# A change to a kernel

A Trainium2 kernel in raw Bass. Each change is traced through the code before it is run; then its result is given, and at the end why.

## The inputs

From the reference program:

~~~python
D_MODEL = 1024
BATCH = 1
SEQ = 1024
DEPTH = 1
DEC_BATCH = 8
DEC_SEQ = 8
PAST_LEN = 256
PAGE_SIZE = 128
BRANCH_W = D_MODEL // 2
GLA_H = 4
GLA_DK = BRANCH_W // (2 * GLA_H)
GLA_DV = BRANCH_W // GLA_H
GLA_LR = 16
GLA_TAU = 16.0
GLA_CHUNK = 64
FOX_HD = 64
FOX_H = BRANCH_W // FOX_HD
FOX_QBLK = 128
CONV_D = BRANCH_W
CONV_W = 3
N_BRANCH = 3
N_EXPERTS = 16
N_GROUPS = 4
EXP_PER_GROUP = N_EXPERTS // N_GROUPS
TOP_K = 2
D_EXPERT = D_MODEL // 4
LN_EPS = 1e-5
DEEPNORM_ALPHA = (2 * DEPTH) ** 0.25
DEEPNORM_BETA = (8 * DEPTH) ** -0.25
IN_SPLITS = (
    ('gla_q', GLA_H * GLA_DK), ('gla_k', GLA_H * GLA_DK), ('gla_v', GLA_H * GLA_DV),
    ('gla_a', GLA_LR), ('gla_r', GLA_H * GLA_DV),
    ('fox_q', FOX_H * FOX_HD), ('fox_k', FOX_H * FOX_HD), ('fox_v', FOX_H * FOX_HD),
    ('fox_f', FOX_H),
    ('conv_b', CONV_D), ('conv_c', CONV_D), ('conv_h', CONV_D),
    ('gate', N_BRANCH * D_MODEL),
)
D_IN = sum(n for _, n in IN_SPLITS)
~~~

The reference program's inputs, by name, type and shape:

~~~text
x_prompt: float32 [1, 1024, 1024]
x_sample: float32 [8, 8, 1024]
cache_fox_k: float32 [1, 20, 128, 8, 64]
cache_fox_v: float32 [1, 20, 128, 8, 64]
cache_fox_logf: float32 [1, 20, 128, 8]
state_gla: float32 [1, 8, 4, 64, 128]
state_conv: float32 [1, 8, 2, 512]
page_table: int32 [8, 2]
w_in: float32 [1, 1024, 7704]
w_gla_a2: float32 [1, 16, 256]
b_gla_a: float32 [1, 256]
gla_norm_g: float32 [1, 512]
b_fox_f: float32 [1, 8]
conv_w: float32 [1, 3, 512]
w_branch: float32 [1, 3, 512, 1024]
w_out: float32 [1, 1024, 1024]
ln1_g: float32 [1, 1024]
ln1_b: float32 [1, 1024]
w_router: float32 [1024, 16]
b_router: float32 [16]
w_e_gate: float32 [1, 16, 1024, 256]
w_e_up: float32 [1, 16, 1024, 256]
w_e_down: float32 [1, 16, 256, 1024]
ln2_g: float32 [1, 1024]
ln2_b: float32 [1, 1024]
~~~

## The kernel

This version passes the check below. Parts that the changes do not touch are left out, as marked.

~~~python
from contextlib import ExitStack
import concourse.bass as bass
import numpy as np
from concourse import mybir
F32 = mybir.dt.float32
F32R = mybir.dt.float32r
I32 = mybir.dt.int32
U32 = mybir.dt.uint32
BF16 = mybir.dt.bfloat16
ALU = mybir.AluOpType
ACT = mybir.ActivationFunctionType
X = mybir.AxisListType.X
D = 1024
KC = D // 128
SEQ = 1024
DB, DT = 8, 8
TOK = SEQ + DB * DT
BW = 512
H_GLA, DK, DV = 4, 64, 128
LR = 16
H_FOX, HD = 8, 64
CHUNK = 64
PAGE = 128
NPAGE = 2
# ... lines 25 to 33 left out
BIG = 1.0e30
class Chain:
    def __init__(self, eng, sem, start=0):
        self.eng, self.sem, self.n = eng, sem, start
# ... lines 38 to 44 left out
    last = [n for n in nums if n + 1 not in nums]
# ... lines 46 to 56 left out
SLAB = 3 * KC * 128
# ... lines 58 to 69 left out
def stage_front(nc, sh):
# ... lines 71 to 112 left out
    with ExitStack() as ctx:
        def sb(name, shape, dt=F32):
            return ctx.enter_context(nc.sbuf_tensor("fr_" + name, shape, dt))
        def sem(name):
            return sh.sem("fr_" + name)
# ... lines 118 to 120 left out
        S = sh.slab_raw[:, RW * W1:RW * W1 + 4 * 2 * DV].rearrange("p (b n) -> p b n", b=4)
# ... lines 122 to 127 left out
        T = sb("T", [128, 3, TOK])
        sg = T[:, 0, 0:768].rearrange("p (b n) -> p b n", b=2)
        rows = T[0:19, 1, 0:BW]
        late = T[:, 1:3, :].rearrange("p a n -> p (a n)")
# ... lines 132 to 134 left out
        z, logf, a = kend[0:H_FOX, :], y[0:H_FOX, :], u[0:H_FOX, 0:TOK]
# ... lines 136 to 138 left out
        qz = sb("qz", [128, 9 * 64])
# ... lines 140 to 164 left out
        POOL_DONE = 8 + 3 + 3 + 5
        sh.front = Shared()
        sh.front.x_in = x_in
        sh.front.units, sh.front.chunks, sh.front.bank2 = (unit_mm, len(units)), (ol_ready, len(chunk)), (b2_free, len(bank2))
        sh.front.unit_free = [(unit_free[i], len(range(i, len(units), 2))) for i in range(2)]
        sh.front.o_st = [(o_st[r], 32 * (len(chunk) // RO)) for r in range(RO)]
        sh.front.gla_st, sh.front.c_st, sh.front.s0_new, sh.front.o_out = (gla_st, 16 * 8), (c_st, 32), (s0_new, 8), (o_out, 2 * NT)
# ... lines 172 to 332 left out
            def transpose_rows():
                eng.wait_ge(c_in, 96)
                eng.wait_ge(x_tail, 2 * NT)
                for c in range(4):
                    mm = eng.transpose(sh.ps[:, 2, 32 * c:32 * c + 19], rows[:, 128 * c:128 * c + 128], sh.ident[0:19, 0:19])
                mm.then_inc(b2_mm, 1)
# ... lines 339 to 814 left out
            def normalise(p):
                eng.wait_ge(o_out, NT * (p + 1))
                eng.tensor_scalar(ss[:, :], ss[:, :], 1.0 / DV, EPS, ALU.mult, ALU.add).then_inc(ss_ready, 1)
                eng.wait_ge(root_ready, p + 1)
                ch(eng.reciprocal(rstd[:, :], ss[:, :]))
                ov = v[:, p].rearrange("p t (h n) -> p (t h) n", h=2)
                eng.tensor_tensor(ov[:, 0:16], ov[:, 0:16], rstd[:, 0:16].unsqueeze(2).broadcast_to([128, 16, DV]), ALU.mult)
                eng.tensor_tensor(ov[0:64, 16:18], ov[0:64, 16:18], rstd[0:64, 16:18].unsqueeze(2).broadcast_to([64, 2, DV]),
                                  ALU.mult).then_inc(on_ready, 1)
# ... lines 824 to 906 left out
def stage_fox(nc, sh):
# ... lines 908 to 911 left out
    with ExitStack() as ctx:
        def sb(name, shape, dt=F32):
            return ctx.enter_context(nc.sbuf_tensor("fx_" + name, shape, dt))
        def sem(name):
            return sh.sem("fx_" + name)
# ... lines 917 to 925 left out
        P, PT = sb("P", [128, 3, SEQ]), sb("PT", [128, 2, 8, 128])
# ... lines 927 to 940 left out
        sh.fox = Shared()
        sh.fox.pv_done, sh.fox.oT_lo, sh.fox.v_st, sh.fox.k_st = (
            (pv_done, 2 * NQ), (oT_lo, NQ), (v_st, 32), (k_st, 32 * 4))
        sh.fox.o_st = [(o_st[i], 32 * (NQ // 2)) for i in range(2)]
# ... lines 945 to 959 left out
        def last(table, Q, h=None):
# ... lines 961 to 965 left out
        def s_bank(Q, h, c):
            return 1 + 2 * (s_no[Q, c] % 2) + h
# ... lines 968 to 1024 left out
        def _(eng):
# ... lines 1026 to 1075 left out
            def transpose_keys(p, g):
                C = k_chunk[p, g]
                eng.wait_ge(unit_free, kq_unit(p, 0, g) + 1)
                if C >= 2:
                    eng.wait_ge(pt_out, C - 1)
                for i in range(3):
                    m = 128 if 3 * g + i < 8 else 64
                    mm = eng.transpose(sh.ps[0:m, 5 + C % 2, 128 * i:128 * i + 128],
                                       kT[:, g % 2, 128 * i:128 * i + m], sh.ident[:, :])
                mm.then_inc(p_tr, 1)
            def scores(Q):
                p, qt = divmod(Q, 8)
                eng.wait_ge(tails, 6 * p + 3 + (qt // 3 if Q else 2) + 1)
                at = slice(128 * qt, 128 * qt + 128)
# ... lines 1090 to 1105 left out
            def transpose_probs(Q, h):
                I = 2 * Q + h
                eng.wait_ge(p_ready, I + 1)
                for c in range(n_chunk(Q)):
                    C = chunk_no[Q, h, c]
                    if C >= 2:
                        eng.wait_ge(pt_out, C - 1)
                    for t in range(4 * c, min(4 * c + 4, Q % 8 + 1)):
                        mm = eng.transpose(sh.ps[:, 5 + C % 2, 128 * (t % 4):128 * (t % 4) + 128],
                                           P[:, I % 3, 128 * t:128 * t + 128], sh.ident[:, :])
                    mm.then_inc(p_tr, 1)
            def weigh_values(Q):
                p, qt = divmod(Q, 8)
                if Q >= 1:
                    eng.wait_ge(oT_lo, Q)
                eng.wait_ge(pt_out, last(chunk_no, Q, 1) + 1)
                for t in range(qt + 1):
                    for h in range(2):
                        mm = eng.matmul(oT[64 * h:64 * h + 64, :], v[:, t, 64 * (2 * p + h):64 * (2 * p + h) + 64],
                                        PT[:, h, t, :], start=(t == 0), stop=(t == qt), skip_group_check=True)
                        if t == qt:
                            mm.then_inc(pv_done, 1)
# ... lines 1128 to 1150 left out
        def _(eng):
# ... lines 1152 to 1172 left out
            def place_keys(p, g):
                n = kq_unit(p, 0, g)
                t0, tn = GROUPS[g]
                pn = min(tn, SEQ - t0)
                raw = copy_out(p, 0, g)
                if p >= 2:
                    eng.wait_ge(s_mm, last(s_no, 8 * (p - 2) + 7) + 1)
                eng.wait_ge(unit_free, n + 1)
                eng.activation(kh[:, p % 2, t0:t0 + pn], raw[:, 0:pn], ACT.Copy).then_inc(k_head, 1)
                if g == 2:
                    eng.activation(sh.kTs[:, p, :], raw[:, pn:tn], ACT.Copy)
# ... lines 1184 to 1221 left out
            def exponent(Q, h):
                I, kn = 2 * Q + h, 128 * (Q % 8 + 1)
                eng.wait_ge(s_out, last(out_no, Q, h) + 1)
                eng.activation(P[:, I % 3, 0:kn], P[:, I % 3, 0:kn], ACT.Exp, scale=-1.0,
                               bias=low[:, I % 4, n_chunk(Q) - 1:n_chunk(Q)],
                               accum_out=rsum[:, Q % 4, h:h + 1]).then_inc(exp_done, 1)
            def place_probs(Q, h):
                if Q >= 1:
                    eng.wait_ge(pv_done, 2 * (Q - 1) + h + 1)
                for c in range(n_chunk(Q)):
                    C = chunk_no[Q, h, c]
                    eng.wait_ge(p_tr, C + 1)
                    nt = min(4, Q % 8 + 1 - 4 * c)
                    eng.activation(PT[:, h, 4 * c:4 * c + nt, :].rearrange("p t n -> p (t n)"),
                                   sh.ps[:, 5 + C % 2, 0:128 * nt], ACT.Copy).then_inc(pt_out, 1)
# ... lines 1237 to 1291 left out
        def _(eng):
# ... lines 1293 to 1328 left out
            def normalise(Q, h):
                I, kn = 2 * Q + h, 128 * (Q % 8 + 1)
                eng.wait_ge(exp_done, I + 1)
                ch(eng.reciprocal(rinv[:, I % 4:I % 4 + 1], rsum[:, Q % 4, h:h + 1]))
                eng.tensor_scalar(P[:, I % 3, 0:kn], P[:, I % 3, 0:kn], rinv[:, I % 4:I % 4 + 1], None,
                                  ALU.mult).then_inc(p_ready, 1)
# ... lines 1335 to 1388 left out
def head_gates(sh, eng, n):
    raw, hi, _lo = weight_views(sh, 2, 12)
    ks = gate_part(n)
    eng.wait_ge(sh.g_loaded, 32 * (n + 1) if n < 8 else 256 + 64 * (n - 7))
    eng.activation(hi[:, n % 2, :, ks], raw[:, :, ks], ACT.Copy, scale=gate_scale(n)).then_inc(sh.g_head, 1)
# ... lines 1394 to 1397 left out
    eng.scalar_tensor_tensor(out=lo[:, n % 2, :, ks], in0=raw[:, :, ks], scalar=gate_scale(n), in1=f32(hi[:, n % 2, :, ks]),
                             op0=ALU.mult, op1=ALU.subtract).then_inc(sh.g_split, 1)
# ... lines 1400 to 1415 left out
def m_count(t, part=1):
    return t + 1 + 3 * part
def out_m_heads(sh, eng, t, ks=slice(0, KC)):
    at = slice(128 * t, min(128 * t + 128, TOK))
    eng.activation(sh.xh[:, ks, at], sh.m[:, ks, at], ACT.Copy).then_inc(sh.m_head, 1)
def out_m_tails(sh, eng, t, ks=slice(0, KC), part=1):
    at = slice(128 * t, min(128 * t + 128, TOK))
    eng.wait_ge(sh.m_head, m_count(t, part))
    eng.tensor_tensor(sh.xl[:, ks, at], sh.m[:, ks, at], f32(sh.xh[:, ks, at]), ALU.subtract).then_inc(sh.m_tail, 1)
def stage_gates(nc, sh):
    UJ = 24
    NP = DB * NPAGE
    R = 2 * DB * DT
    PAST = NPAGE * PAGE
# ... lines 1430 to 1435 stand in the diff
        def sem(name):
# ... lines 1437 to 1463 stand in the diff
        sh.gates = Shared()
# ... lines 1465 to 1482 stand in the diff
        def _(eng):
            ch = Chain(eng, pool_s)
            ch(eng.memset(after[:, :], 1.0))
# ... lines 1486 to 1506 stand in the diff
                if i == 10:
                    eng.wait_ge(k_tr, 11)
                n = page(eng, i)
# ... lines 1510 to 1516 stand in the diff
                if i >= RK:
                    eng.wait_ge(k_tr, i - RK + 1)
                n = page(eng, i)
                eng.dma_start(kp(i), sh.cache_fox_k[0, bass.ds(n, 1)].rearrange("o s h d -> (o s) (h d)")
# ... lines 1521 to 1527 stand in the diff
                    eng.dma_start(f32(dst[:, :, :]), src[j].rearrange("(k p) n -> p k n", p=128)).then_inc(o_in, 16)
            eng.wait_ge(*sh.fox.v_st)
            eng.wait_ge(*sh.fox.pv_done)
            for i in range(NP):
                n = load_page(i)
# ... lines 1533 to 1539 stand in the diff
            eng.wait_ge(pv_mm, 4)
            load_branch(0)
            eng.wait_ge(oT_lo, 2)
            for dst, src in ((sh.oT_hi, soh), (sh.oT_lo, sol)):
                eng.dma_start(dst[1, :, SEQ:TOK].rearrange("(c p) n -> p c n", p=128), f32(src[:, :, :])).then_inc(stored, 16)
            for n in range(5, 9):
                load_gates(sh, eng, n)
            eng.wait_ge(stored, 32)
# ... lines 1548 to 1551 left out
                for s in range(2, 5 if j == 1 else 4):
                    load_gates(sh, eng, 4 * j + 4 + s)
# ... lines 1554 to 1561 stand in the diff
                u, part = divmod(n, 4)
                if part == 0:
# ... lines 1564 to 1569 left out
                    if u == 7:
                        eng.wait_ge(*sh.fox.oT_lo)
                    if u >= 8:
                        eng.wait_ge(sg_ready, u - 1)
                mm = gate_quarter(sh, eng, sh.ps[:, gate_bank(0, u), :], u, part)
                if part == 3:
                    mm.then_inc(gate_mm, 1)
            def gate_pieces(a, b):
                for n in range(a, b):
                    gate_piece(n)
            def transpose_keys(i):
                eng.wait_ge(k_in[i % RK], 16 * (i // RK + 1))
                if i >= 2:
                    eng.wait_ge(k_out, i - 1)
                for p in range(4):
# ... lines 1585 to 1652 stand in the diff
                    v = 3 * (2 * s + c) + g
                    if j > 0 or v >= 4:
# ... lines 1655 to 1666 left out
            def branch(j, s, c):
                if s == 0 and c == 0:
# ... lines 1669 to 1707 stand in the diff
                    branch(0, s, c)
            eng.wait_ge(oT_lo, 2)
# ... lines 1710 to 1718 left out
        def _(eng):
            def first_gate(u):
# ... lines 1721 to 1775 stand in the diff
                for p in range(4):
                    mm = eng.activation(soh[r, p, :].rearrange("p (b t) -> p b t", b=DB), o[r, p, :, h, :], ACT.Copy)
                mm.then_inc(oT_hi, 1)
            first_gate(20)
            first_gate(21)
            head_gates(sh, eng, 4)
            first_gate(22)
            first_gate(23)
            eng.wait_ge(stored, 32)
            head_gates(sh, eng, 5)
# ... lines 1786 to 1788 left out
            for j in (1, 2):
                for s in range(4):
# ... lines 1791 to 1798 left out
                    elif s == 2:
                        eng.wait_ge(br_mm, UJ * j + 6 * s + 6)
                        eng.wait_ge(sh.pre_in, 16)
                        eng.activation(sh.slab_hi[:, 0:SLAB], sh.slab_raw[:, :], ACT.Copy).then_inc(sh.pre_head, 1)
# ... lines 1803 to 1808 left out
        @block.vector
        def _(eng):
# ... lines 1811 to 1839 stand in the diff
                eng.wait_ge(br_mm, v + 1)
                eng.scalar_tensor_tensor(out=sh.m[:, fb, t0:t0 + tn], in0=sh.m[:, fb, t0:t0 + tn], scalar=1.0,
                                         in1=sh.ps[:, branch_bank(v), 0:tn], op0=ALU.add, op1=ALU.mult).then_inc(m_done, 1)
            def accumulate(j, v):
                fb, (t0, tn) = v // 3, GROUPS[v % 3]
# ... lines 1845 to 1849 left out
                eng.tensor_tensor(sh.m[:, fb, t0:t0 + tn], sh.m[:, fb, t0:t0 + tn], sg[:, v % 4, 0:tn],
                                  ALU.add).then_inc(m_done, 1)
            ch(eng.memset(qbd[:, :, :, :, :], 0.0))
            for h in range(2):
# ... lines 1854 to 1887 stand in the diff
                r = slice(64 * h, 64 * h + 64)
                for p in range(4):
                    last = eng.tensor_tensor(sol[r, p, :].rearrange("p (b t) -> p b t", b=DB), o[r, p, :, h, :],
                                             f32(soh[r, p, :]).rearrange("p (b t) -> p b t", b=DB), ALU.subtract)
                last.then_inc(oT_lo, 1)
# ... lines 1893 to 1931 left out
    ch(eng.reduce_max(best, value, axis=X))
    if n == 1:
        ch(eng.scalar_tensor_tensor(out=out, in0=value, scalar=best, in1=desc, op0=ALU.is_equal, op1=ALU.mult))
# ... lines 1935 to 1939 left out
def pick_two(sh, eng, ch, c, ts):
# ... lines 1941 to 1944 left out
    at = 0
# ... lines 1946 to 1954 left out
    ch(eng.scalar_tensor_tensor(out=pm, in0=sh.oh1[:, ts, :], scalar=-4.0, in1=pm, op0=ALU.mult, op1=ALU.add))
    first_max(sh, eng, ch, c, ts, pm, sh.v2[:, ts], sh.oh2[:, ts, :], NE)
def stage_out(nc, sh):
    TB = 3
    with ExitStack() as ctx:
        def sb(name, shape, dt=F32):
            return ctx.enter_context(nc.sbuf_tensor("wo_" + name, shape, dt))
        def sem(name):
            return sh.sem("wo_" + name)
        w_raw = sb("w_raw", [128, KC - TB, D])
        KS = 2 * SLAB // D
        part = [t[:, :].rearrange("p (k n) -> p k n", k=KS) for t in (sh.slab_hi, sh.slab_lo)]
# ... lines 1967 to 1984 left out
        sh.early.desc = sb("desc", [128, NE])
        stored = [sh.dma_sem(f"wo_stored{i}") for i in range(TB)]
        sh.rows_stored = [(stored[i], stores_done(NT // TB, i)) for i in range(TB)]
# ... lines 1988 to 2098 left out
        def _(eng):
# ... lines 2100 to 2111 left out
            def exponent(i, ts):
                eng.wait_ge(exp_in, i + 1)
                eng.activation(sh.early.e[:, ts, :], sh.early.e[:, ts, :], ACT.Exp).then_inc(exp_out, 1)
# ... lines 2115 to 2146 left out
        def _(eng):
# ... lines 2148 to 2192 left out
            def normalise(t):
# ... lines 2194 to 2238 left out
NTILE = (2 * TOK - NE) // 128 + NE
WC = 2048
RGU, RDN, RX, RY = 3, 2, 4, 2
def routing(nc, sh, ctx, mo):
    def sb(name, shape, dt=F32):
        return ctx.enter_context(nc.sbuf_tensor("rt_" + name, shape, dt))
    def sem(name):
        return ctx.enter_context(nc.semaphore("rt_" + name))
# ... lines 2247 to 2250 left out
    last = slice(NT - 1, NT)
# ... lines 2252 to 2259 left out
    base = sb("base", [128, NE, NT])
    before_, ones = sb("before", [128, 128]), sb("ones", [128, 128])
# ... lines 2262 to 2268 left out
    late = mo.y[:, :, :].rearrange("p a n -> p (a n)")
    in_blk = late[:, 0:N2 * NTILE].rearrange("p (s n) -> p s n", s=N2)
    found, own = sb("found", [128, NTILE], I32), sb("own", [128, 1])
    (pool_s, dve_s, act_s, exp_in, oh_ready, r_mm, slots_ready, slots_mm) = (sem(n) for n in (
        "pool", "dve", "act", "exp_in", "oh_ready", "r_mm", "slots_ready", "slots_mm"))
    quarters = [slice(0, 5), slice(5, NT), slice(NT, NT + 5), slice(NT + 5, 2 * NT)]
    POOL_DONE = 14
# ... lines 2276 to 2298 left out
        def exponent(eng):
            eng.wait_ge(exp_in, 1)
            eng.activation(c8.e[:, last, :], c8.e[:, last, :], ACT.Exp).then_inc(act_s, 1)
# ... lines 2302 to 2384 left out
def stage_experts(nc, sh):
    with ExitStack() as ctx:
        def sb(name, shape, dt=F32):
            return ctx.enter_context(nc.sbuf_tensor("mo_" + name, shape, dt))
        def sem(name):
            return ctx.enter_context(nc.semaphore("mo_" + name))
# ... lines 2391 to 2402 left out
        mo.eid, mo.after = sb("eid", [128, 1], I32), sb("after", [1, NE], I32)
# ... lines 2404 to 2688 left out
        def _(eng):
# ... lines 2690 to 2757 left out
            def normalise(t):
                c = slice(t, t + 1)
                eng.wait_ge(mean_ready, t + 1)
                eng.wait_ge(t_in[t], 16)
                ch(eng.scalar_tensor_tensor(out=y[:, t % 2, :], in0=total(t), scalar=negmean[:, c], in1=gb,
                                            op0=ALU.add, op1=ALU.mult))
                eng.wait_ge(std_ready, t + 1)
                ch(eng.reciprocal(rstd[:, c], std[:, c]))
                eng.scalar_tensor_tensor(out=total(t), in0=y[:, t % 2, :], scalar=rstd[:, c], in1=bb,
                                         op0=ALU.mult, op1=ALU.add).then_inc(o_ready, 1)
# ... lines 2768 to 2773 left out
def build(nc, ins, outs, upto=99):
    sh = Shared()
    sh.x_prompt = ins["x_prompt"]
    sh.x_sample = ins["x_sample"]
    sh.cache_fox_k = ins["cache_fox_k"]
    sh.cache_fox_v = ins["cache_fox_v"]
    sh.cache_fox_logf = ins["cache_fox_logf"]
    sh.state_gla = ins["state_gla"]
    sh.state_conv = ins["state_conv"]
    sh.page_table = ins["page_table"]
    sh.w_in = ins["w_in"]
    sh.w_gla_a2 = ins["w_gla_a2"]
    sh.b_gla_a = ins["b_gla_a"]
    sh.gla_norm_g = ins["gla_norm_g"]
    sh.b_fox_f = ins["b_fox_f"]
    sh.conv_w = ins["conv_w"]
    sh.w_branch = ins["w_branch"]
    sh.w_out = ins["w_out"]
    sh.ln1_g = ins["ln1_g"]
    sh.ln1_b = ins["ln1_b"]
    sh.w_router = ins["w_router"]
    sh.b_router = ins["b_router"]
    sh.w_e_gate = ins["w_e_gate"]
    sh.w_e_up = ins["w_e_up"]
    sh.w_e_down = ins["w_e_down"]
    sh.ln2_g = ins["ln2_g"]
    sh.ln2_b = ins["ln2_b"]
    sh.y_prompt = outs["y_prompt"]
    sh.y_sample = outs["y_sample"]
    sh.prompt_fox_k = outs["prompt_fox_k"]
    sh.prompt_fox_v = outs["prompt_fox_v"]
    sh.prompt_fox_logf = outs["prompt_fox_logf"]
    sh.prompt_gla = outs["prompt_gla"]
    sh.prompt_conv = outs["prompt_conv"]
    sh.sample_fox_k = outs["sample_fox_k"]
    sh.sample_fox_v = outs["sample_fox_v"]
    sh.sample_fox_logf = outs["sample_fox_logf"]
    sh.sample_gla = outs["sample_gla"]
    sh.sample_conv = outs["sample_conv"]
    sh.oT_hi = nc.dram_tensor("oT_hi", [3, BW, TOK], F32, kind="Internal").ap()
    sh.oT_lo = nc.dram_tensor("oT_lo", [3, BW, TOK], F32, kind="Internal").ap()
    sh.x1_dram = nc.dram_tensor("x1_dram", [128 + TOK, D], F32, kind="Internal").ap()
    sh.acc_dram = nc.dram_tensor("acc_dram", [128 + TOK, D], F32, kind="Internal").ap()
    sh.c_dram = nc.dram_tensor("c_dram", [4, H_FOX, TOK], F32, kind="Internal").ap()
    with ExitStack() as ctx:
        def sb(name, shape, dt=F32):
            return ctx.enter_context(nc.sbuf_tensor(name, shape, dt))
        sems, used = ctx.enter_context(ExitStack()), []
        def sem(name):
            used.append(sems.enter_context(nc.semaphore(name)))
            return used[-1]
        sh.sem = sem
        sh.dma_sem = lambda name: ctx.enter_context(nc.semaphore(name))
        sh.ps = ctx.enter_context(nc.psum_tensor("ps", [128, 8, 512], F32))
        sh.ident = sb("ident", [128, 128])
        sh.fox_w_in = [sem("fox_w_in0"), sem("fox_w_in1")]
        sh.fox_head, sh.fox_tail = sem("fox_head"), sem("fox_tail")
        sh.gate_mm, sh.sg_ready = sem("gate_mm"), sem("sg_ready")
        sh.half_head, sh.half_tail = sem("half_head"), sem("half_tail")
        sh.g_loaded, sh.g_head, sh.g_split = sem("g_loaded"), sem("g_head"), sem("g_split")
        sh.pre_in, sh.pre_head, sh.pre_tail = sem("pre_in"), sem("pre_head"), sem("pre_tail")
        sh.m_head, sh.m_tail = sem("m_head"), sem("m_tail")
        sh.lg = sb("lg", [128, NT, NE])
        sh.oh1, sh.oh2 = sh.ps[:, 0, 0:NT * NE].rearrange("p (t e) -> p t e", e=NE), sh.lg
        sh.v1, sh.v2 = (sh.ps[:, 0, NT * (NE + i):NT * (NE + i) + NT] for i in range(2))
# ... lines 2839 to 2844 stand in the diff
            stage_front(nc, sh)
            sh.heads = dense.enter_context(nc.sbuf_tensor("heads", [128, D], F32))
            sh.qs, sh.kTs = (sh.heads[:, 256 * i:256 * i + 256].rearrange("p (c n) -> p c n", c=4) for i in range(2))
            sh.vs = sh.heads[0:DB * DT, 512:1024]
            sh.pages = dense.enter_context(nc.sbuf_tensor("pages", [1, DB * NPAGE], I32))
            with ExitStack() as over:
                sh.early = choice_space(nc, over, "ch_")
            with ExitStack() as over:
                sh.m = over.enter_context(nc.sbuf_tensor("m", [128, KC, TOK], F32))
# ... lines 2854 to 2856 left out
            dense.enter_context(nc.sbuf_tensor("m_space", [128, KC, TOK], F32))
# ... lines 2858 to 2883 left out
    for name, shape in _OUTS:
# ... lines 2885 to 2888 left out
~~~

## The check

Each version is built for the chip and then run in the instruction-level simulator with its race detector on. The run must end, and the outputs must be finite and agree with the reference within bounds. A version can fail by a data race, a semaphore race, a deadlock, NaN or inf, wrong values, a read of memory that it has not written, or a refusal by the build. The simulator fills memory that was never written with NaN and refuses most reads of bytes that still belong to an earlier tile.

## Change 1, to the kernel above

~~~diff
--- before.py
+++ after.py
@@ -1430,6 +1430,7 @@
     KN = PAST + DB * DT
     RK = 4
     FIRST = 30
+    SEL = DB * H_FOX + DT + H_FOX
     with ExitStack() as ctx:
         def sb(name, shape, dt=F32):
             return ctx.enter_context(nc.sbuf_tensor("gt_" + name, shape, dt))
@@ -1437,27 +1438,29 @@
             return sh.sem("gt_" + name)
         w_raw, w_hi, w_lo = weight_views(sh, 2, 12)
         with ExitStack() as pages:
-            lf, cneg, v_pages = (pages.enter_context(nc.sbuf_tensor("gt_" + n, shape, F32)) for n, shape in (
-                ("lf", [128, DB, NPAGE, H_FOX]), ("cneg", [H_FOX, DB * DT]), ("vp", [128, NP, BW])))
+            lf, v_pages = (pages.enter_context(nc.sbuf_tensor("gt_" + n, shape, F32)) for n, shape in (
+                ("lf", [128, NPAGE, DB, H_FOX]), ("vp", [128, NP, BW])))
         oh, ol = sb("oh", [128, 4, TOK], F32R), sb("ol", [128, 4, TOK], F32R)
         sg = sb("sg", [128, 4, 384])
         mx, nm, rsum, rinv = (sb(n, [128, 4]) for n in ("mx", "nm", "rsum", "rinv"))
         flat = sg[:, :, :].rearrange("p a n -> p (a n)")
-        KT = flat[:, 0:1024].rearrange("p (b c n) -> p b c n", b=2, c=4)
-        PT = flat[:, 1024:1536].rearrange("p (b g n) -> p b g n", b=2, g=NPAGE)
+        PT = flat[:, 0:1024].rearrange("p (b g j c s n) -> p b g j c s n", b=2, g=NPAGE, j=2, c=4, s=2)
+        rows = flat[:, 1024:1280].rearrange("p (b n) -> p b n", b=2)
+        PTn = flat[0:DB * DT, 1280:1536].rearrange("p (b n) -> p b n", b=2)
         spare = [w_raw[:, c, 8:12, :].rearrange("p k n -> p (k n)") for c in range(2)]
         qbd = spare[0].rearrange("p (c b h t) -> p c b h t", c=4, b=DB, h=2)
-        selh = spare[1][0:H_FOX, :].rearrange("p (c n) -> p c n", c=4)
+        sel = spare[1][0:SEL, :].rearrange("p (c n) -> p c n", c=4)
         soh, sol = (w[:, 1, 0, 8:10, :].rearrange("p k n -> p (k n)").rearrange("p (c n) -> p c n", c=4) for w in (w_hi, w_lo))
         late = [sh.m[:, fb, :] for fb in range(8)]
-        after, ones, at = late[5][:, 0:128], late[5][:, 128:256], late[5][:, 256:384].rearrange("p (i h) -> p i h", h=H_FOX)
-        tsel, bsel = late[5][0:DT, 384:512], late[5][0:DB, 512:640]
-        tmask, bmask = late[5][0:DT, 640:704], late[5][0:DB, 704:768]
+        after, ones = late[5][:, 0:128], late[5][:, 128:256]
+        bias = late[5][0:SEL, 768:768 + KN]
         P = late[6][:, 0:2 * KN].rearrange("p (b n) -> p b n", b=2)
-        ST = late[7][:, 0:512].rearrange("p (b i h t) -> p b i h t", b=2, i=NP, h=2)
-        PTn = late[7][0:DB * DT, 512:768].rearrange("p (b n) -> p b n", b=2)
+        qz = late[7][:, 0:1024].rearrange("p (c j b s n) -> p c j b s n", c=4, j=2, b=4, s=2)
+        def KT(i):
+            at = SLAB + 2 * SLAB * (i % DB // 4) + 12 * 128 * (i % 4) + 8 * 128
+            return sh.slabs[:, at:at + 512].rearrange("p (c n) -> p c n", c=4)
         def kp(i):
-            return late[7 - i % RK // 2][:, BW * (i % 2):BW * (i % 2) + BW]
+            return late[(4, 6)[i % RK // 2]][:, BW * (i % 2):BW * (i % 2) + BW]
         def vp(i):
             return v_pages[:, i, :]
         split = sh.g_split
@@ -1465,18 +1468,24 @@
         gate_mm, sg_ready = sh.gate_mm, sh.sg_ready
         (o_in, br_mm, mul_done, m_done) = (sem(n) for n in ("o_in", "br_mm", "mul_done", "m_done"))
         sh.gates.br_mm, sh.gates.m_done = (br_mm, 3 * UJ), (m_done, 3 * UJ)
-        (pool_s, dve_s, lf_in, k_tr, k_out, a_mm, st_mm, st_out, s_mm, nm_ready, exp_done, p_ready,
-         p_tr, pt_out, pn_out, pv_mm, oT_hi, oT_lo, stored, q_ready) = (sem(n) for n in (
-             "pool", "dve", "lf_in", "k_tr", "k_out", "a_mm", "st_mm", "st_out", "s_mm",
-             "nm_ready", "exp_done", "p_ready", "p_tr", "pt_out", "pn_out", "pv_mm", "oT_hi", "oT_lo", "stored", "q_ready"))
+        (pool_s, dve_s, lf_in, k_tr, k_out, past_mm, s_mm, nm_ready, exp_done, p_ready,
+         p_tr, pt_out, pn_out, pv_mm, row_out, row_tr, oT_hi, oT_lo, stored, score_in) = (sem(n) for n in (
+             "pool", "dve", "lf_in", "k_tr", "k_out", "past_mm", "s_mm", "nm_ready", "exp_done",
+             "p_ready", "p_tr", "pt_out", "pn_out", "pv_mm", "row_out", "row_tr", "oT_hi", "oT_lo", "stored", "score_in"))
         k_in = [sem(f"k_in{i}") for i in range(RK)]
         v_in = sh.dma_sem("gt_v_in")
         block = sh.block
         last_page = sh.cache_fox_k.shape[1] - 1
         def page(eng, i):
-            return eng.value_load(sh.pages[0:1, i:i + 1], min_val=0, max_val=last_page)
+            g, b = divmod(i, DB)
+            at = b * NPAGE + g
+            return eng.value_load(sh.pages[0:1, at:at + 1], min_val=0, max_val=last_page)
         def gate_bank(j, v):
             return (4, 7)[v % 2] if j == 0 else v % 4
+        def s_bank(p):
+            return (5, 6, 2, 3)[p]
+        def probs(j):
+            return sh.ps[:, 0, 0:256].rearrange("p (g c j n) -> p g c j n", g=NPAGE, c=4, j=2)[:, :, :, j, :]
         def branch_bank(v):
             return (5, 6, 4, 7)[v % 4]
         @block.gpsimd
@@ -1486,21 +1495,27 @@
             ch(eng.affine_select(out=after[:, :], in_=after[:, :], compare_op=ALU.is_gt, fill=0.0, base=0,
                                  pattern=[[-1, 128]], channel_multiplier=1))
             ch(eng.memset(ones[:, :], 1.0))
-            for m, fill, pattern in ((tsel, 1.0, [[0, 2 * DB], [-1, DT]]), (bsel, 1.0, [[-1, DB], [0, 2 * DT]]),
-                                     (bmask, 0.0, [[-1, DB], [0, DT]])):
-                ch(eng.memset(m[:, :], 0.0 if fill else -BIG))
-                view = m[:, :].rearrange("p (a b) -> p a b", a=pattern[0][1])
-                ch(eng.affine_select(out=view, in_=view, compare_op=ALU.not_equal, fill=fill, base=0, pattern=pattern,
+            ch(eng.memset(bias[:, :], 0.0))
+            keys, own = bias[0:DB * H_FOX + DT, PAST:KN], bias[0:DB * H_FOX, PAST:KN]
+            view = keys.rearrange("p (b t) -> p b t", b=DB)
+            ch(eng.affine_select(out=view, in_=view, compare_op=ALU.is_ge, fill=-BIG, base=-DB * H_FOX,
+                                 pattern=[[0, DB], [-1, DT]], channel_multiplier=1))
+            ch(eng.memset(own, 0.0))
+            view = own.rearrange("p (b t) -> p b t", b=DB)
+            ch(eng.affine_select(out=view, in_=view, compare_op=ALU.is_ge, fill=-BIG, base=0,
+                                 pattern=[[-H_FOX, DB], [0, DT]], channel_multiplier=1))
+            ch(eng.affine_select(out=view, in_=view, compare_op=ALU.is_ge, fill=-BIG, base=H_FOX - 1,
+                                 pattern=[[H_FOX, DB], [0, DT]], channel_multiplier=-1))
+            ch(eng.memset(sel[:, :, :], 0.0))
+            for p in range(4):
+                view = sel[:, p, :].rearrange("p (b h t) -> p b h t", b=DB, h=2)
+                ch(eng.affine_select(out=view, in_=view, compare_op=ALU.not_equal, fill=1.0, base=-2 * p,
+                                     pattern=[[-H_FOX, DB], [-1, 2], [0, DT]], channel_multiplier=1))
+                ch(eng.affine_select(out=view, in_=view, compare_op=ALU.not_equal, fill=1.0, base=-DB * H_FOX,
+                                     pattern=[[0, DB], [0, 2], [-1, DT]], channel_multiplier=1))
+                ch(eng.affine_select(out=view, in_=view, compare_op=ALU.not_equal, fill=1.0,
+                                     base=-DB * H_FOX - DT - 2 * p, pattern=[[0, DB], [-1, 2], [0, DT]],
                                      channel_multiplier=1))
-            ch(eng.memset(tmask[:, :], 0.0))
-            view = tmask[:, :].rearrange("p (b t) -> p b t", b=DB)
-            ch(eng.affine_select(out=view, in_=view, compare_op=ALU.is_ge, fill=-BIG, base=0, pattern=[[0, DB], [-1, DT]],
-                                 channel_multiplier=1))
-            ch(eng.memset(selh[:, :, :], 0.0))
-            for p in range(4):
-                view = selh[:, p, :].rearrange("p (b h t) -> p b h t", b=DB, h=2)
-                ch(eng.affine_select(out=view, in_=view, compare_op=ALU.not_equal, fill=1.0, base=-2 * p,
-                                     pattern=[[0, DB], [-1, 2], [0, DT]], channel_multiplier=1))
             for i in range(NP):
                 if i == 4:
                     eng.wait_ge(k_tr, 6)
@@ -1510,7 +1525,7 @@
                 eng.dma_start(vp(i), sh.cache_fox_v[0, bass.ds(n, 1)].rearrange("o s h d -> (o s) (h d)")
                               ).then_inc(v_in, 16)
             eng.wait_ge(v_in, 16 * NP)
-        POOL_DONE = 3 + 6 + 2 + 5
+        POOL_DONE = 3 + 5 + 13
         @block.sync
         def _(eng):
             def load_page(i):
@@ -1521,7 +1536,7 @@
                               ).then_inc(k_in[i % RK], 16)
                 return n
             def load_logf(i, n):
-                eng.dma_start(lf[:, i // NPAGE, i % NPAGE, :],
+                eng.dma_start(lf[:, i // DB, i % DB, :],
                               sh.cache_fox_logf[0, bass.ds(n, 1)].rearrange("o s h -> (o s) h")).then_inc(lf_in, 16)
             def load_branch(j):
                 for dst, src in ((oh, sh.oT_hi), (ol, sh.oT_lo)):
@@ -1533,7 +1548,8 @@
                 load_logf(i, n)
                 if i == 5:
                     load_gates(sh, eng, 2)
-            eng.dma_start(cneg[:, :], sh.c_dram[1, :, SEQ:TOK]).then_inc(lf_in, 16)
+            eng.wait_ge(pool_s, 8)
+            eng.dma_start(bias[DB * H_FOX + DT:SEL, PAST:KN], sh.c_dram[1, :, SEQ:TOK]).then_inc(lf_in, 16)
             load_gates(sh, eng, 3)
             eng.wait_ge(s_mm, 4)
             load_gates(sh, eng, 4)
@@ -1554,8 +1570,6 @@
             eng.wait_ge(split, 16)
             eng.dma_start(sh.slab_raw[:, :].rearrange("p (k n) -> p k n", k=3),
                           sh.w_out[0, 0:384, :].rearrange("(k p) n -> p k n", p=128)).then_inc(sh.pre_in, 16)
-        def st_bank(p):
-            return sh.ps[:, 2 + p // 2, 256 * (p % 2):256 * (p % 2) + 256]
         @block.tensor
         def _(eng):
             def gate_piece(n):
@@ -1585,68 +1599,62 @@
                     mm = eng.transpose(sh.ps[:, i % 2, 128 * p:128 * p + 128], kp(i)[:, 128 * p:128 * p + 128],
                                        sh.ident[:, :])
                 mm.then_inc(k_tr, 1)
-            def past_scores(i):
-                b, g = divmod(i, NPAGE)
-                if i == 0:
-                    eng.wait_ge(q_ready, 2)
-                eng.wait_ge(k_out, i + 1)
+            def past_scores(g):
+                if g == 0:
+                    eng.wait_ge(score_in, 3)
+                eng.wait_ge(k_out, DB * (g + 1))
                 for p in range(4):
-                    at0 = 128 * g + 16 * b
-                    mm = eng.matmul(st_bank(p)[:, at0:at0 + 16], KT[:, i % 2, p, :],
-                                    qbd[:, p, b].rearrange("p h t -> p (h t)"), start=True, stop=True, skip_group_check=True)
-                mm.then_inc(st_mm, 1)
+                    for j in range(2):
+                        for c in range(4):
+                            mm = eng.matmul(sh.ps[32 * c:32 * c + 32, s_bank(p), 128 * g:128 * g + 128],
+                                            qz[:, p, j, c].rearrange("p s n -> p (s n)"), KT(2 * c + j)[:, p, :],
+                                            start=(j == 0), stop=False, skip_group_check=True)
+                mm.then_inc(past_mm, 1)
             def decay():
                 eng.wait_ge(lf_in, 16 * NP + 16)
-                rows = [lf[:, :, g, :] for g in range(NPAGE)]
-                eng.matmul(sh.ps[:, 6, 0:64], after[:, :], rows[0], start=True, stop=False, skip_group_check=True)
-                eng.matmul(sh.ps[:, 6, 0:64], ones[:, :], rows[1], start=False, stop=True, skip_group_check=True)
-                eng.matmul(sh.ps[:, 6, 64:128], after[:, :], rows[1], start=True, stop=True,
-                           skip_group_check=True).then_inc(a_mm, 1)
+                eng.wait_ge(k_out, NP)
+                logf = [lf[:, g].rearrange("p b h -> p (b h)") for g in range(NPAGE)]
+                out = sh.ps[0:DB * H_FOX, 1, 0:PAST]
+                eng.matmul(out[:, 0:128], logf[0], after[:, :], start=True, stop=False, skip_group_check=True)
+                eng.matmul(out[:, 0:128], logf[1], ones[:, :], start=False, stop=True, skip_group_check=True)
+                eng.matmul(out[:, 128:256], logf[1], after[:, :], start=True, stop=True,
+                           skip_group_check=True).then_inc(past_mm, 1)
             def row_scores(p):
-                out = sh.ps[:, 5 + p % 2, :]
-                if p >= 2:
-                    eng.wait_ge(exp_done, p - 1)
-                new = out[:, PAST:KN]
-                eng.matmul(new, qbd[:, p].rearrange("p b h t -> p (b h t)"), sh.kTs[:, p, :], start=True, stop=False,
-                           skip_group_check=True)
-                eng.matmul(new, selh[:, p, :], cneg[:, :], start=False, stop=False, skip_group_check=True)
-                eng.matmul(new, tsel[:, :], tmask[:, :], start=False, stop=False, skip_group_check=True)
-                eng.matmul(new, bsel[:, :], bmask[:, :], start=False, stop=True, skip_group_check=True)
-                eng.wait_ge(st_out, p + 1)
-                for g in range(NPAGE):
-                    mm = eng.transpose(out[:, 128 * g:128 * g + 128],
-                                       ST[:, p % 2, DB * g:DB * g + DB].rearrange("p b h t -> p (b h t)"), sh.ident[:, :])
-                mm.then_inc(s_mm, 1)
+                out = sh.ps[:, s_bank(p), 0:KN]
+                if p == 0:
+                    eng.wait_ge(score_in, 4)
+                eng.matmul(out[:, PAST:KN], qbd[:, p].rearrange("p b h t -> p (b h t)"), sh.kTs[:, p, :], start=True,
+                           stop=False, skip_group_check=True)
+                eng.matmul(out, sel[:, p, :], bias[:, :], start=False, stop=True, skip_group_check=True).then_inc(s_mm, 1)
             def transpose_probs(p):
                 eng.wait_ge(p_ready, p + 1)
                 if p >= 1:
                     eng.wait_ge(pt_out, p)
-                    eng.wait_ge(pn_out, p)
+                    eng.wait_ge(pn_out, 2 * p)
                 bank = sh.ps[:, 0, :]
                 eng.transpose(bank[0:64, 256:384], P[:, p % 2, PAST:KN], sh.ident[:, :])
                 for g in range(NPAGE):
                     mm = eng.transpose(bank[:, 128 * g:128 * g + 128], P[:, p % 2, 128 * g:128 * g + 128], sh.ident[:, :])
                 mm.then_inc(p_tr, 1)
-            def weigh_values(p, part):
+            def weigh_values(p):
                 cc = slice(128 * p, 128 * p + 128)
-                out = sh.ps[:, 1, cc]
-                if part == 0:
-                    if p == 0:
-                        eng.wait_ge(v_in, 16 * NP)
-                    eng.wait_ge(pn_out, p + 1)
-                    eng.wait_ge(pt_out, p + 1)
-                    eng.matmul(out, sh.vs[:, cc], PTn[:, p % 2, :], start=(p == 0), stop=False, skip_group_check=True)
-                for i in range(4 * part, 4 * part + 4):
-                    b, g = divmod(i, NPAGE)
-                    mm = eng.matmul(out[:, 16 * b:16 * b + 16], vp(i)[:, cc], PT[:, p % 2, g, 16 * b:16 * b + 16],
-                                    start=False, stop=(i == NP - 1), skip_group_check=True)
-                if part == 3:
-                    mm.then_inc(pv_mm, 1)
-            def weigh_between(p, n):
-                for part in range(4):
-                    weigh_values(p, part)
-                    if part < 3:
-                        gate_piece(n + part)
+                if p == 0:
+                    eng.wait_ge(v_in, 16 * NP)
+                eng.wait_ge(pn_out, 2 * p + 2)
+                eng.wait_ge(pt_out, p + 1)
+                eng.matmul(sh.ps[:, s_bank(p), 0:128], PTn[:, p % 2, :], sh.vs[:, cc], start=True, stop=False,
+                           skip_group_check=True)
+                for g in range(NPAGE):
+                    for j in range(2):
+                        for c in range(4):
+                            mm = eng.matmul(sh.ps[32 * c:32 * c + 32, s_bank(p), 0:128],
+                                            PT[:, p % 2, g, j, c].rearrange("p s n -> p (s n)"),
+                                            vp(DB * g + 2 * c + j)[:, cc], start=False,
+                                            stop=(g == NPAGE - 1 and j == 1), skip_group_check=True)
+                mm.then_inc(pv_mm, 1)
+            def transpose_rows(p):
+                eng.wait_ge(row_out, p + 1)
+                eng.transpose(sh.ps[:, 1, 128 * p:128 * p + 128], rows[:, p % 2, :], sh.ident[:, :]).then_inc(row_tr, 1)
             def units(j, s, c, kind, bank, ks, hi, lo, done, groups):
                 for g in groups:
                     t0, tn = GROUPS[g]
@@ -1669,39 +1677,46 @@
                     eng.wait_ge(o_in, 32 * j + 32)
                 units(j, s, c, "branch", branch_bank, range(4), oh, ol, br_mm, range(3))
             gate_pieces(24, FIRST)
-            for i in range(NP + 1):
-                if i < NP:
-                    transpose_keys(i)
-                if i >= 1:
-                    past_scores(i - 1)
-                gate_piece(FIRST + i)
+            n = FIRST
+            for i in range(NP):
+                transpose_keys(i)
+                gate_piece(n)
+                n += 1
+                if i % DB == DB - 1:
+                    past_scores(i // DB)
+                if i % 4 == 3:
+                    gate_piece(n)
+                    n += 1
             eng.wait_ge(pool_s, POOL_DONE)
             decay()
-            gate_pieces(47, 49)
+            gate_pieces(50, 52)
             row_scores(0)
-            gate_pieces(49, 51)
             row_scores(1)
-            gate_pieces(51, 53)
+            gate_piece(52)
+            row_scores(2)
+            row_scores(3)
+            gate_piece(53)
             transpose_probs(0)
-            gate_pieces(53, 55)
-            row_scores(2)
-            gate_pieces(55, 57)
-            weigh_between(0, 57)
+            gate_piece(54)
+            weigh_values(0)
+            gate_piece(55)
+            transpose_probs(1)
+            gate_piece(56)
+            weigh_values(1)
+            transpose_rows(0)
+            gate_piece(57)
+            transpose_probs(2)
+            gate_piece(58)
+            weigh_values(2)
+            transpose_rows(1)
+            gate_piece(59)
+            transpose_probs(3)
             gate_piece(60)
-            transpose_probs(1)
+            weigh_values(3)
+            transpose_rows(2)
             gate_pieces(61, 63)
-            row_scores(3)
-            gate_pieces(63, 65)
-            weigh_between(1, 65)
-            gate_piece(68)
-            transpose_probs(2)
-            gate_pieces(69, 71)
-            weigh_between(2, 71)
-            gate_piece(74)
-            transpose_probs(3)
-            gate_pieces(75, 77)
-            weigh_between(3, 77)
-            gate_pieces(80, 96)
+            transpose_rows(3)
+            gate_pieces(63, 96)
             for s in range(4):
                 eng.wait_ge(split, 4 + s + 1)
                 for c in range(2):
@@ -1721,55 +1736,63 @@
                 fb, (t0, tn) = u // 3, GROUPS[u % 3]
                 if u == 6:
                     eng.wait_ge(*sh.fox.v_st)
-                if fb == 5 and u % 3 == 0:
+                if fb == 4 and u % 3 == 0:
                     eng.wait_ge(k_tr, NP)
                 eng.wait_ge(gate_mm, u + 1)
                 eng.activation(sh.m[:, fb, t0:t0 + tn], sh.ps[:, gate_bank(0, u), 0:tn], ACT.Tanh,
                                scale=0.5).then_inc(sg_ready, 1)
             def place_keys(i):
                 eng.wait_ge(k_tr, i + 1)
+                if i >= DB:
+                    eng.wait_ge(past_mm, 1)
                 if i >= 2:
-                    eng.wait_ge(st_mm, i - 1)
                     eng.wait_ge(k_out, i)
-                eng.activation(KT[:, 0].rearrange("p c n -> p (c n)"), sh.ps[:, 0, :], ACT.Copy).then_inc(k_out, 1)
+                eng.activation(KT(i).rearrange("p c n -> p (c n)"), sh.ps[:, 0, :], ACT.Copy).then_inc(k_out, 1)
             def exponent(p):
                 eng.wait_ge(nm_ready, p + 1)
                 if p >= 2:
                     eng.wait_ge(p_tr, p - 1)
-                eng.activation(P[:, p % 2, :], sh.ps[:, 5 + p % 2, 0:KN], ACT.Exp, bias=nm[:, p:p + 1],
+                eng.activation(P[:, p % 2, :], sh.ps[:, s_bank(p), 0:KN], ACT.Exp, bias=nm[:, p:p + 1],
                                accum_out=rsum[:, p:p + 1]).then_inc(exp_done, 1)
             def place_probs(p):
                 eng.wait_ge(p_tr, p + 1)
                 if p >= 2:
                     eng.wait_ge(pv_mm, p - 1)
-                eng.activation(PT[:, p % 2].rearrange("p g n -> p (g n)"), sh.ps[:, 0, 0:256], ACT.Copy).then_inc(pt_out, 1)
+                eng.activation(PT[:, p % 2, :, 0, :, 0, :], probs(0), ACT.Copy).then_inc(pt_out, 1)
             head_half(sh, eng, 1)
             first_gate(6)
-            for i in range(0, NP, 2):
-                place_keys(i)
-                if i % 4 == 0:
-                    first_gate(7 + i // 4)
-                if i == 8:
-                    head_gates(sh, eng, 2)
+            place_keys(0)
+            first_gate(7)
+            place_keys(2)
+            place_keys(4)
+            first_gate(8)
+            place_keys(6)
+            first_gate(9)
+            place_keys(8)
+            head_gates(sh, eng, 2)
+            place_keys(10)
+            first_gate(10)
+            place_keys(12)
+            place_keys(14)
             first_gate(11)
+            first_gate(12)
             exponent(0)
-            first_gate(12)
             exponent(1)
             place_probs(0)
-            head_gates(sh, eng, 3)
+            exponent(2)
             first_gate(13)
-            exponent(2)
-            first_gate(14)
             place_probs(1)
             exponent(3)
+            place_probs(2)
+            first_gate(14)
+            place_probs(3)
+            head_gates(sh, eng, 3)
             first_gate(15)
             first_gate(16)
-            place_probs(2)
             first_gate(17)
-            place_probs(3)
             first_gate(18)
             first_gate(19)
-            eng.wait_ge(pv_mm, 4)
+            eng.wait_ge(row_tr, 4)
             o = sh.ps[:, 1, :].rearrange("p (c b h t) -> p c b h t", c=4, b=DB, h=2)
             for h in range(2):
                 r = slice(64 * h, 64 * h + 64)
@@ -1811,29 +1834,29 @@
             ch = Chain(eng, dve_s)
             def place_keys(i):
                 eng.wait_ge(k_tr, i + 1)
-                if i >= 2:
-                    eng.wait_ge(st_mm, i - 1)
+                if i >= DB:
+                    eng.wait_ge(past_mm, 1)
                 eng.wait_ge(k_out, i)
-                eng.tensor_copy(KT[:, 1].rearrange("p c n -> p (c n)"), sh.ps[:, 1, :]).then_inc(k_out, 1)
-            def add_decay(p):
-                if p >= 2:
-                    eng.wait_ge(s_mm, p - 1)
-                eng.tensor_tensor(ST[:, p % 2], st_bank(p).rearrange("p (i h t) -> p i h t", h=2, t=DT),
-                                  at[:, :, 2 * p:2 * p + 2].unsqueeze(3).broadcast_to([128, NP, 2, DT]),
-                                  ALU.add).then_inc(st_out, 1)
+                eng.tensor_copy(KT(i).rearrange("p c n -> p (c n)"), sh.ps[:, 1, :]).then_inc(k_out, 1)
             def maximum(p):
                 eng.wait_ge(s_mm, p + 1)
-                ch(eng.reduce_max(mx[:, p:p + 1], sh.ps[:, 5 + p % 2, 0:KN], axis=X))
+                ch(eng.reduce_max(mx[:, p:p + 1], sh.ps[:, s_bank(p), 0:KN], axis=X))
                 eng.tensor_scalar(nm[:, p:p + 1], mx[:, p:p + 1], -1.0, None, ALU.mult).then_inc(nm_ready, 1)
             def normalise(p):
                 eng.wait_ge(exp_done, p + 1)
                 ch(eng.reciprocal(rinv[:, p:p + 1], rsum[:, p:p + 1]))
                 eng.tensor_scalar(P[:, p % 2, :], P[:, p % 2, :], rinv[:, p:p + 1], None, ALU.mult).then_inc(p_ready, 1)
             def place_new(p):
-                eng.wait_ge(pt_out, p + 1)
+                eng.wait_ge(p_tr, p + 1)
                 if p >= 2:
                     eng.wait_ge(pv_mm, p - 1)
+                eng.tensor_copy(PT[:, p % 2, :, 1, :, 1, :], probs(1)).then_inc(pn_out, 1)
                 eng.tensor_copy(PTn[:, p % 2, :], sh.ps[0:64, 0, 256:384]).then_inc(pn_out, 1)
+            def place_rows(p):
+                eng.wait_ge(pv_mm, p + 1)
+                if p >= 2:
+                    eng.wait_ge(row_tr, p - 1)
+                eng.tensor_copy(rows[:, p % 2, :], sh.ps[:, s_bank(p), 0:128]).then_inc(row_out, 1)
             def multiply(v):
                 fb, (t0, tn) = v // 3, GROUPS[v % 3]
                 eng.wait_ge(sg_ready, v + 1)
@@ -1854,34 +1877,41 @@
                 r = slice(64 * h, 64 * h + 64)
                 for p in range(4):
                     last = eng.tensor_copy(qbd[r, p, :, h, :], sh.qs[r, p, :].rearrange("p (b t) -> p b t", b=DB))
-                last.then_inc(q_ready, 1)
+                last.then_inc(score_in, 1)
+            ch(eng.memset(qz[:, :, :, :, :, :], 0.0))
+            eng.wait_ge(score_in, 2)
+            for j in range(2):
+                last = eng.tensor_copy(qz[:, :, j, :, j, :],
+                                       qbd[:, :, :, :, :].rearrange("p c (b j) h t -> p c b j (h t)", j=2)[:, :, :, j, :])
+            last.then_inc(score_in, 1)
             tail_half(sh, eng, 1)
             eng.wait_ge(sh.half_tail, 2)
             eng.sem_inc(split, 1)
             for i in range(1, NP, 2):
                 place_keys(i)
+                if i == 1:
+                    ch(eng.memset(PT[:, :, :, :, :, :, :], 0.0))
                 if i == 9:
                     tail_gates(sh, eng, 2)
-            eng.wait_ge(a_mm, 1)
-            ch(eng.tensor_copy(at[:, :, :].rearrange("p i h -> p (i h)"), sh.ps[:, 6, 0:128]))
-            eng.wait_ge(st_mm, NP)
-            add_decay(0)
-            add_decay(1)
+            eng.wait_ge(past_mm, 3)
+            eng.tensor_copy(bias[0:DB * H_FOX, 0:PAST], sh.ps[0:DB * H_FOX, 1, 0:PAST]).then_inc(score_in, 1)
             maximum(0)
-            add_decay(2)
+            maximum(1)
             normalise(0)
-            maximum(1)
-            add_decay(3)
+            maximum(2)
             normalise(1)
+            maximum(3)
             place_new(0)
-            maximum(2)
             normalise(2)
+            normalise(3)
+            place_new(1)
+            place_rows(0)
+            place_new(2)
+            place_rows(1)
+            place_new(3)
+            place_rows(2)
+            place_rows(3)
             tail_gates(sh, eng, 3)
-            place_new(1)
-            maximum(3)
-            normalise(3)
-            place_new(2)
-            place_new(3)
             o = sh.ps[:, 1, :].rearrange("p (c b h t) -> p c b h t", c=4, b=DB, h=2)
             eng.wait_ge(oT_hi, 2)
             for h in range(2):
@@ -2839,6 +2869,8 @@
         with ExitStack() as dense, nc.Block() as sh.block:
             sh.xh = dense.enter_context(nc.sbuf_tensor("xh", [128, KC, TOK], F32R))
             sh.xl = dense.enter_context(nc.sbuf_tensor("xl", [128, KC, TOK], F32R))
+            with ExitStack() as over:
+                sh.slabs = over.enter_context(nc.sbuf_tensor("slabs", [128, 5 * SLAB], F32))
             sh.slab_raw = dense.enter_context(nc.sbuf_tensor("slab_raw", [128, SLAB], F32))
             sh.slab_hi = dense.enter_context(nc.sbuf_tensor("slab_hi", [128, 2 * SLAB], F32R))
             sh.slab_lo = dense.enter_context(nc.sbuf_tensor("slab_lo", [128, 2 * SLAB], F32R))
~~~

### Trace

Step 1, hunks in order.
- Setup: adds `SEL` = 64+8+8 = 80; drops `cneg`; swaps the axes of `lf`. Places `PT`, `rows`, `PTn` in `sg`, `bias` in late[5], `qz` in late[7], `KT(i)` in `sh.slabs`, and `kp` in late[4] and late[6].
- Semaphores and helpers: adds `past_mm`, `row_out`, `row_tr`, `score_in`; `page` runs group-major; `s_bank` = banks 5, 6, 2, 3; `probs(j)` views bank 0.
- Pool: builds `bias` and `sel`; POOL_DONE = 21.
- Sync: `lf` index, DMA of -c rows into `bias` after `pool_s` 8.
- Tensor: `past_scores`, `decay`, `row_scores`, `weigh_values` rewritten; `transpose_rows` added; order of gate pieces changed.
- Scalar and Vector: `place_keys`, `place_probs`, `place_new`, `place_rows`, zero fills, new order.
- Build: `sh.slabs` allocated and released just before the three slabs.

Step 2, pool count. `after` takes a memset and a select, then `ones`: 3. `bias` takes memset, select, memset, select, select: 5, so `pool_s` 8 precedes the DMA into rows 72 to 79. `sel` takes one memset plus 4 x 3 selects: 13. The total 21 equals `POOL_DONE = 3 + 5 + 13`, and decay follows `eng.wait_ge(pool_s, POOL_DONE)`.

Step 3, extents. `bias` is columns 768 to 1087 of a 1088-wide row. `PT` is 2·2·2·4·2·16 = 1024 columns, `rows` 256, `PTn` 256, together 1536 = 4·384. `SLAB` = 3072; KT offsets are 3072 + 6144·(0 or 1) + 1536·(i%4) + 1024, so the last end is 9216+4608+1536 = 15360 = 5·SLAB. If the allocations stack in order, these are parts 8:12 of the hi and lo slabs. Whether unseen half-weight code uses those parts is left out, so nothing is concluded about it. `memset(PT[...])` and `memset(qz[...])` name many free dimensions, but each range is contiguous; whether the builder merges them is not shown.

Step 4, semaphore counts. `score_in` rises only on Vector: two qbd copies, one qz, one bias, total 4. `past_scores` waits 3 and `row_scores(0)` waits 4. `past_mm` rises only on Tensor: 1, 2, then 3 at decay; the bias copy waits 3. `pn_out` rises twice per p, and its waits are 2p and 2p+2. These agree.

Step 5, can the order of pieces deadlock? In the key loop pieces run 30 to 49. `first_gate(7)` needs piece 31 (trip 1), `first_gate(8)` piece 35 (trip 4), `first_gate(9)` piece 39, issued after `past_scores(0)`, which needs k_out 8; keys 0 to 7 are placed before `first_gate(9)` on Scalar. `first_gate(10)` needs 43, issued in trip 11 after keys up to 9. `first_gate(12)` needs piece 51, issued before `row_scores(0)`. `first_gate(13)` needs 55, issued before `transpose_probs(1)`; `first_gate(14)` needs 59, before `transpose_probs(3)`. No cycle appears.

Step 6, reuse of KT. For i >= 8 both copiers do `eng.wait_ge(past_mm, 1)`, and `past_scores(0)` has read all eight slots by then. For group 1, k_out 16 precedes the reads. Closed by those lines.

Step 7, do the past scores survive in PSUM until `bias` is added? Take p=0, bank 5. `past_scores(0)`, g=0, columns 0:128: j=0 has `start=(j == 0)` true on each quadrant c, j=1 adds. Matmul c fills partitions 32c to 32c+31 with batches 2c and 2c+1, so at this point the scores are right and bits are set on columns 0:128.
`past_scores(1)`, columns 128:256: j=0 starts again in the same bank and quadrants. The Trainium skill's PSUM page states that a first matmul clears the written bits over the whole 2 KiB bank times the quadrants it writes, leaving data. So bits of columns 0:128 go clear; columns 128:256 become set.
`row_scores(0)` then issues `eng.matmul(out[:, PAST:KN], ... start=True` on all 128 partitions of bank 5. Bits of columns 0:256 are now all clear; only 256:320 are set.
Next, `eng.matmul(out, sel[:, p, :], bias[:, :], start=False, stop=True` covers columns 0:320. On 256:320 it adds. On 0:256 bits are clear, so it overwrites: q·k of the cached pages is replaced by the decay sum alone.

Step 8, is that bank-wide clear what the run models? The removed `weigh_values` used `start=(p == 0)` in bank 1, and its p=3 slice, columns 384:512, had earlier received key transposes. With a clear limited to the written columns, p=3 would have added to stale keys. That version passed, so the bank-wide clear is in force. The same overwrite happens for p = 1, 2, 3 in banks 6, 2, 3, because each row_scores starts anew in its bank. `skip_group_check=True` removes the group check from these matmuls.

Step 9, what follows numerically? Columns 0:256 hold sums of log forget gates selected by `sel`, all finite. Maximum, Exp, reciprocal stay finite. The attention over past pages loses its query-key term, which changes sample-row fox outputs for every batch and head; `y_sample` differs far beyond rounding.

Step 10, does `weigh_values` share the fault? It starts once with all 128 partitions, columns 0:128, and every later matmul has start=False on those columns in its own quadrant. Bits are set by the first, so the sums are right. `transpose_rows` has four transposes into bank 1 with nothing accumulating. Sound.

Step 11, bank 0 readers. `place_new` now does `eng.wait_ge(p_tr, p + 1)` where it previously waited for `pt_out`. Scalar's `place_probs(p)` also waits only p_tr p+1. Are the two reads ordered? For p=2 both can be released by the same third increment, and nothing separates them. The PSUM page counts two engines reading one bank and quadrant at once as a collision. So a bank conflict is possible too, if the detector counts reads against reads; the text of the check does not settle that.

Step 12, other bank hand-overs. Decay writes bank 1 after `eng.wait_ge(k_out, NP)`; the first row transpose into bank 1 comes after the bias copy through score_in 4. Branch units in banks 5 and 6 come after transposes that waited for `row_out`. These hold.

Step 13, weighing. The lost past scores occur on every schedule and follow from the printed start flags. The unordered pair of reads in bank 0 is a second fault, dependent on how read pairs are judged. The forecast is finite but wrong sample outputs, with a bank conflict report as the main alternative.

Verdict before the run: it gives wrong values (chance of passing: 5 in 100).

### Result

The version failed with a data race.

~~~text
PsumBankConflict: PSUM bank conflict (core 0): Activation READ(ps) and the earlier DVE READ(ps) both use PSUM bank 0, partitions 0-31, and nothing orders them: the earlier instruction is DVE instruction #782 and engine Activation is only synchronized with DVE instructions through #774.
Prior Instruction I-12083 : DVE TensorCopy out=[dt.float32@gt_sg_set+1280:[[1536, 64], [1, 128]]] in=[dt.float32@ps_set+256:[[4096, 64], [1, 128]]]  update:S[gt_pn_out]++1
Current Instruction I-11812 : ACT Activation wait:S[gt_p_tr]>=1 out=[dt.float32@gt_sg_set:[[1536, 128], [256, 2], [32, 4], [1, 16]]] in=[dt.float32@ps_set:[[4096, 128], [32, 8], [1, 16]], 0, 1, 0] func=ActivationFunctionType.Copy  update:S[gt_pt_out]++1
~~~

## Trying a fix

Step 11 names it: DVE #782, `place_new(0)`'s PTn copy, and Activation's `place_probs(0)` both read bank 0 after `gt_p_tr` 1; Activation is synchronized only through #774. The repair restores `place_new`'s `pt_out` wait. Step 7's lost scores can be kept with one start per bank and quadrant.

~~~diff
--- before.py
+++ after.py
@@ -1609,5 +1609,5 @@
                             mm = eng.matmul(sh.ps[32 * c:32 * c + 32, s_bank(p), 128 * g:128 * g + 128],
                                             qz[:, p, j, c].rearrange("p s n -> p (s n)"), KT(2 * c + j)[:, p, :],
-                                            start=(j == 0), stop=False, skip_group_check=True)
+                                            start=(g == 0 and j == 0), stop=False, skip_group_check=True)
                 mm.then_inc(past_mm, 1)
             def decay():
@@ -1624,5 +1624,5 @@
                 if p == 0:
                     eng.wait_ge(score_in, 4)
-                eng.matmul(out[:, PAST:KN], qbd[:, p].rearrange("p b h t -> p (b h t)"), sh.kTs[:, p, :], start=True,
+                eng.matmul(out[:, PAST:KN], qbd[:, p].rearrange("p b h t -> p (b h t)"), sh.kTs[:, p, :], start=False,
                            stop=False, skip_group_check=True)
                 eng.matmul(out, sel[:, p, :], bias[:, :], start=False, stop=True, skip_group_check=True).then_inc(s_mm, 1)
@@ -1848,5 +1848,5 @@
                 eng.tensor_scalar(P[:, p % 2, :], P[:, p % 2, :], rinv[:, p:p + 1], None, ALU.mult).then_inc(p_ready, 1)
             def place_new(p):
-                eng.wait_ge(p_tr, p + 1)
+                eng.wait_ge(pt_out, p + 1)
                 if p >= 2:
                     eng.wait_ge(pv_mm, p - 1)
~~~

`pt_out` p+1 follows Activation's read, and the next `transpose_probs` waits for both readers; no wait cycle appears. The g=0, j=0 matmuls clear all four quadrants of each score bank, so later first writes to 128:256 and 256:320 overwrite, and the bias matmul adds everywhere. The main remaining risk is the left-out code around KT's place in the slabs, or a fault hidden behind this early race. A pass is more likely than not. Chance of passing: 77 in 100.

The patched version passed the check.

The run confirms that the three hunks together pass; it was not run on a chip. The `pt_out` wait really orders the two reads, so the patch cures the fault, giving up the overlap of Scalar's and Vector's copies out of bank 0. The two start-flag hunks were not tested alone: no printed run shows the wrong scores, though the flags follow from step 7. The new layout of scores, `bias` and `KT` all stays.

## Why change 1 failed

The deciding rule is in the message and agrees with the Trainium skill's PSUM page: two engines may not use one bank and quadrant at once, reads against reads included. The page reports ScalarE-read with VectorE-read raising `PSUM_COLLISION` with mostly wrong data, so a chip would be harmed whenever the two reads overlap.

Before the change, `place_new` waited `pt_out`, which put its read after Scalar's. The other direction was and is held by `transpose_probs`, which waits for both readers before it raises `p_tr` again.

The trace in hindsight. Step 11 found the lines but left them open: "the text of the check does not settle that". The check's text indeed does not name read pairs, but the PSUM page that the step cites includes them, which was enough to call the pair a fault. Its sentence that `place_probs(p)` waits only for `p_tr` is not exact for the p=2 it takes: from p=2 on both readers also wait for `pv_mm`, which orders neither read against the other.

Step 13 then ranked the pair below the start flags, as "dependent on how read pairs are judged". The missing order follows from the two printed `p_tr` waits, not from a lucky schedule, and the detector can stop the run there, while wrong values show only when outputs are compared.

Step 5 says keys 0 to 7 are placed "on Scalar"; the odd ones are placed on Vector, and its conclusion is unaffected. Step 7's arithmetic holds on the printed flags and names a second fault, which the earlier stop kept from showing.

To carry over. When a change makes a Vector and a Scalar copy out of one PSUM bank wait on the same producer semaphore, check that something still orders the two: unordered reads of one bank and quadrant can collide even at different columns.
